# A change to a kernel

A Trainium2 kernel in raw Bass. Each change is traced through the code before it is run; then its result is given, and at the end why.

## The inputs

From the reference program:

~~~python
D_MODEL = 1024
BATCH = 1
SEQ = 1024
DEPTH = 2
DEC_BATCH = 8
DEC_SEQ = 16
PAST_LEN = 1024
CHUNK = 64
Q_BLOCK = 128
N_EVEN = (DEPTH + 1) // 2
N_ODD = DEPTH // 2
DN_ALPHA = (2.0 * DEPTH) ** 0.25
DN_BETA = (8.0 * DEPTH) ** -0.25
LN_EPS = 1e-5
NORM_EPS = 1e-6
ROPE_THETA = 500000.0
MLA_HEADS = 8
MLA_Q_LORA = 256
MLA_KV_LORA = 256
MLA_NOPE = 64
MLA_ROPE = 32
MLA_V = 64
MLA_SCALE = (MLA_NOPE + MLA_ROPE) ** -0.5
RET_HEADS = 8
RET_DK = 64
RET_DV = 64
RET_THETA = 10000.0
GLA_HEADS = 4
GLA_DK = 64
GLA_DV = 128
GLA_LOW_RANK = 16
GLA_GATE_NORM = 16.0
SWA_HEADS = 8
SWA_KV_HEADS = 2
SWA_GROUP = SWA_HEADS // SWA_KV_HEADS
SWA_HD = 64
WINDOW = 128
WINDOW_CHUNKS = WINDOW // CHUNK
SWA_ROT = SWA_HD // 4
SWA_SCALE = SWA_HD ** -0.5
D_FF = 2816
CONV_W = 3
EVEN_SIZES = (MLA_Q_LORA, MLA_KV_LORA, MLA_ROPE, RET_HEADS * RET_DK, RET_HEADS * RET_DK, RET_HEADS * RET_DV, RET_HEADS * RET_DV)
IN_EVEN = sum(EVEN_SIZES)
IN_ODD = sum(ODD_SIZES)
~~~

The reference program's inputs, by name, type and shape:

~~~text
x_prompt: float32 [1, 1024, 1024]
x_sample: float32 [8, 16, 1024]
cache_mla_ckv: float32 [1, 8, 1024, 256]
cache_mla_kpe: float32 [1, 8, 1024, 32]
state_ret: float32 [1, 8, 8, 64, 64]
state_gla: float32 [1, 8, 4, 64, 128]
cache_swa_k: float32 [1, 8, 128, 2, 64]
cache_swa_v: float32 [1, 8, 128, 2, 64]
state_ffn_conv: float32 [2, 8, 2, 5632]
w_in_even: float32 [1, 1024, 2592]
mla_q_norm: float32 [1, 256]
mla_w_uq: float32 [1, 256, 768]
mla_kv_norm: float32 [1, 256]
mla_w_ukv: float32 [1, 256, 1024]
ret_norm: float32 [1, 512]
w_out_even: float32 [1, 1024, 1024]
w_in_odd: float32 [1, 1024, 2320]
gla_w_a2: float32 [1, 16, 256]
gla_b_a: float32 [1, 256]
gla_norm: float32 [1, 512]
swa_sinks: float32 [1, 8]
w_out_odd: float32 [1, 1024, 1024]
ffn_w_up: float32 [2, 1024, 5632]
ffn_conv_w: float32 [2, 3, 5632]
ffn_conv_b: float32 [2, 5632]
ffn_w_down: float32 [2, 2816, 1024]
ln_mix_g: float32 [2, 1024]
ln_mix_b: float32 [2, 1024]
ln_ffn_g: float32 [2, 1024]
ln_ffn_b: float32 [2, 1024]
~~~

## The kernel

This version passes the check below. Parts that the changes do not touch are left out, as marked.

~~~python
from contextlib import contextmanager
import numpy as np
import concourse.bass as bass
from concourse import mybir
F = mybir.dt.float32
R = mybir.dt.float32r
ACT = mybir.ActivationFunctionType
ALU = mybir.AluOpType
AX = mybir.AxisListType
P = 128
D = 1024
KD = D // P
SEQ = 1024
TP = SEQ // P
NT = TP + 1
# ... lines 16 to 26 left out
FF = 2816
NJ = FF // P
# ... lines 29 to 31 left out
class Chain:
    def __init__(self, eng, sem):
        self.eng, self.sem, self.done, self.n, self.i, self.per = eng, sem, 0, 0, None, 0
    def __call__(self, ins):
        self.n += 1
        ins.then_inc(self.sem, 1)
        self.eng.wait_ge(self.sem, self.done + self.n + (0 if self.i is None else self.i * self.per))
    @contextmanager
    def loop(self, count, per):
        self.done, self.n, self.per = self.done + self.n, 0, per
        with self.eng.Fori(0, count) as i:
            self.i = i
            yield i
        assert self.n == per, (str(self.sem), "links in a turn:", self.n)
        self.done, self.n, self.i = self.done + count * per, 0, None
class Ctx:
    def __init__(self, nc, A):
        self.nc, self.A = nc, A
    def sb(self, name, shape, dt=F):
        return self.nc.alloc_sbuf_tensor(name, shape, dt)
    def sem(self, name):
        return self.nc.alloc_semaphore(name=name)
def one(ap, i):
    return ap[bass.ds(i, 1)].squeeze(0)
class Split:
    def __init__(self, c, name, n, width, src, ring=4, raw=None):
# ... lines 58 to 62 left out
        self.w_hi = c.sem(name + "_hi_done")
        self.w_split = [c.sem(f"{name}_split_{e}") for e in ("pool", "dve")]
    def load(self, sp, i=0, ks=None):
# ... lines 66 to 68 left out
    def make_hi(self, act, i=0, ks=None):
        for k in ks or range(self.n):
            act.wait_ge(self.ld[k % self.ring], i * (self.n // self.ring) * 16 + (k // self.ring + 1) * 16)
            self.c.nc.scalar.activation(self.hi[:, k, :], self.raw[:, k % self.ring, :], ACT.Copy).then_inc(self.w_hi, 1)
# ... lines 73 to 75 left out
    def make_lo(self, eng, ops, half, i=0, ks=None):
        for k in ks or range(half, self.n, 2):
            eng.wait_ge(self.w_hi, i * self.n + k + 1)
            ops.tensor_tensor(self.lo[:, k, :], self.raw[:, k % self.ring, :],
                              self.hi[:, k, :].bitcast(F), ALU.subtract).then_inc(self.w_split[half], 1)
# ... lines 81 to 91 left out
        last = mm3(c.nc, out, (c.xTh[:, k, xs], c.xTl[:, k, xs]), (w.hi[:, k, cols], w.lo[:, k, cols]),
                   k == 0, k == KD - 1)
    return last
def phase_latents(c, M):
    nc, A, PS = c.nc, c.A, c.PS
# ... lines 97 to 100 left out
    xl, xh = c.sem("x_chunk_loaded"), c.sem("x_chunk_hi")
    xl = [xl] + [c.sem(f"x_chunk_loaded{k}") for k in range(1, KD)]
    xs_ = c.sem("x_chunk_split")
    ms = c.sem("masks_loaded")
# ... lines 105 to 109 left out
    prj, ev, tr, tev, kp = (c.sem("lat_" + s) for s in ("projected", "evacuated", "transposed", "latT_ready", "kpe_projected"))
    rs_in, rs_out, nd, ld, outs, dch, ach = (c.sem("lat_" + s) for s in
                                       ("squares", "rstd", "normed", "consts", "stored", "dve", "act"))
    with nc.Block() as block:
        @block.sync
        def _(sp):
            for k in range(KD):
                sp.dma_start(raw[:, k, :], A["xT"][:, k * TOK:(k + 1) * TOK]).then_inc(xl[k], 16)
                w.load(sp, ks=(k,))
            sp.dma_start(c.ident[:], A["ident"]).then_inc(ms, 16)
            sp.dma_start(c.masks[:], A["masks"]).then_inc(ms, 16)
            sp.dma_start(nrm[:], A["lat_norm"].partition_broadcast(P)).then_inc(ld, 16)
            sp.dma_start(M.T[64:128, :], A["kpe_tab"]).then_inc(ld, 16)
            sp.wait_ge(nd, 1)
            sp.dma_start(A["o_ckv_p"].rearrange("(t p) c -> p t c", p=P), lat[:, 0:TP, 256:512]).then_inc(outs, 16)
            sp.dma_start(A["o_ckv_s"], lat[:, TP, 256:512]).then_inc(outs, 16)
            sp.wait_ge(kp, 4)
            sp.dma_start(A["o_kpe"], M.KT[64:96, :]).then_inc(outs, 16)
            sp.wait_ge(outs, 48)
            sp.wait_ge(ms, 32)
        @block.gpsimd
        def _(pool):
            w.free_slots(pool)
            w.make_lo(pool, nc.gpsimd, 0)
        @block.tensor
        def _(pe):
            for k in range(KD):
                pe.wait_ge(xs_, k + 1)
                w.wait(pe, k)
                for t in range(WAVE):
                    ts = slice(t * P, (t + 1) * P)
# ... lines 141 to 143 left out
            for t in range(WAVE, NT):
                if t >= 8:
                    pe.wait_ge(ev, t - 7)
                project_tile(c, pe, w, t, PS[:, t % 8, :], slice(0, 512)).then_inc(prj, 1)
# ... lines 148 to 163 left out
        def _(act):
            for k in range(KD):
                act.wait_ge(xl[k], 16)
                nc.scalar.activation(c.xTh[:, k, :], raw[:, k, :], ACT.Copy).then_inc(xh, 1)
                w.make_hi(act, ks=(k,))
            for t in range(NT):
                act.wait_ge(prj, t + 1)
                for s in range(2):
                    if t or s:
                        act.wait_ge(ach, 2 * t + s)
                    nc.scalar.activation(sq[:], PS[:, t % 8, s * 256:(s + 1) * 256], ACT.Square,
                                         accum_out=ss[:, 2 * t + s:2 * t + s + 1]).then_inc(ach, 1)
                nc.scalar.activation(lat[:, t, :], PS[:, t % 8, :], ACT.Copy).then_inc(ev, 1)
            act.wait_ge(rs_in, 1)
            nc.scalar.activation(ss[:], ss[:], ACT.Ln).then_inc(ach, 1)
            act.wait_ge(ach, 2 * NT + 1)
            nc.scalar.activation(ss[:], ss[:], ACT.Exp, scale=-0.5).then_inc(rs_out, 1)
            for t in range(NT):
                act.wait_ge(tr, t + 1)
                nc.scalar.activation(M.latT[:, :, t * P:(t + 1) * P],
                                     PS[:, 6 + t % 2, :].rearrange("p (q n) -> p q n", q=4), ACT.Copy).then_inc(tev, 1)
        @block.vector
        def _(dve):
            link = Chain(dve, dch)
            for k in range(KD):
                dve.wait_ge(xh, k + 1)
                nc.vector.tensor_tensor(c.xTl[:, k, :], raw[:, k, :], c.xTh[:, k, :].bitcast(F), ALU.subtract).then_inc(xs_, 1)
# ... lines 191 to 194 left out
            nc.vector.tensor_scalar(ss[:], ss[:], 1.0 / 256, NORM_EPS, ALU.mult, ALU.add).then_inc(rs_in, 1)
# ... lines 196 to 210 left out
    link(nc.vector.tensor_reduce(out=mx, in_=scores, axis=AX.X, op=ALU.max))
    return nc.vector.tensor_scalar(nm, mx, -scale, None, ALU.mult)
def phase_mla_prompt(c, M):
    nc, A, PS = c.nc, c.A, c.PS
# ... lines 215 to 227 left out
    (wvl, wla, wlb, vp, vr, prj, ca, cd, kcp, ap_, ar, sc, nms, ex, tr, ptd, pta, pv, ow, dch) = (c.sem("mla_" + s) for s in names)
# ... lines 229 to 238 left out
    with nc.Block() as block:
        @block.gpsimd
        def _(pool):
            pool.sem_inc(ap_, 2)
            pool.sem_inc(ow, 1)
        @block.sync
        def _(sp):
            sp.dma_start(M.wuv[:], A["w_uv"]).then_inc(wvl, 16)
            sp.dma_start(M.rows[:], A["mla_rows"]).then_inc(wvl, 16)
            with sp.Fori(0, MLA_H // 2) as r:
                for x in range(2):
                    h = 2 * r + x
                    sp.wait_ge(ap_, h + 1)
                    sp.dma_start(wq[:, x], one(A["w_uq"], h)).then_inc(wl[x], 16)
                    sp.dma_start(wk[:, x], one(A["w_uk"], h)).then_inc(wl[x], 16)
                    sp.dma_start(wkT[:, x], one(A["w_ukT"], h)).then_inc(wl[x], 16)
# ... lines 255 to 338 left out
        def _(act):
            for t in range(TP):
                act.wait_ge(vp, t + 1)
                nc.scalar.activation(V[:, t, :], PS[:, t % 2, :], ACT.Copy).then_inc(vr, 1)
            with act.Fori(0, MLA_H // 2) as r:
# ... lines 344 to 351 left out
                def absorbed(x):
                    act.wait_ge(ap_, 2 * r + x + 3)
                    nc.scalar.activation(M.qabs[:, :, bass.ds(2 * r + x, 1), :].squeeze(2),
                                         PS[:, 7 if x else 5, 0:256].rearrange("p (s n) -> p s n", s=2), ACT.Copy).then_inc(ar, 1)
# ... lines 356 to 365 left out
                for u in range(U):
# ... lines 367 to 373 left out
                    if i >= 4:
                        act.wait_ge(tr, U * r + u + 1)
                        nc.scalar.activation(PTs[:, u % 2, 4:i + 1, :], PS[:, 5, 0:(i - 3) * P].rearrange("p (b n) -> p b n", n=P),
                                             ACT.Copy).then_inc(pta, 1)
# ... lines 378 to 418 left out
def phase_mla_sample(c, M):
    nc, A, PS = c.nc, c.A, c.PS
# ... lines 421 to 433 left out
    (kl0, kl1, ol_, vl, qd, sc, nms, ex, tr, pt, pv, orr, otr, otd, uv, dch) = (c.sem("ms_" + s) for s in names)
    rcd = c.sem("ms_reciprocal")
    kl = (kl0, kl1)
    scored = PS[:, 0:3, :].rearrange("p b n -> p (b n)")[:, 0:NK * P]
    def ge(eng, sem, v):
        if not isinstance(v, int) or v > 0:
            eng.wait_ge(sem, v)
# ... lines 441 to 450 left out
    with nc.Block() as block:
        @block.gpsimd
        def _(pool):
            for started in (otr, otd):
                pool.sem_inc(started, 1)
            pool.dma_start(ckv[:], A["c_ckv"][0]).then_inc(vl, 16)
            with pool.Fori(0, NB - 1) as b:
                pool.wait_ge(pv, b + 1)
                pool.dma_start(ckv[:], one(A["c_ckv"], b + 1)).then_inc(vl, 16)
        @block.sync
        def _(sp):
            sp.dma_start(M.KT[96:97, 0:NB * P], A["mla_own"]).then_inc(ol_, 16)
            def load(b, s):
                sp.dma_start(ckvT[:, s], one(A["c_ckvT"], b)).then_inc(kl[s], 16)
                sp.dma_start(kpeT[s][64:96, 0:PAST], one(A["c_kpeT"], b)).then_inc(kl[s], 16)
            load(0, 0)
            load(1, 1)
            with sp.Fori(0, NB // 2 - 1) as r:
                for s in range(2):
                    sp.wait_ge(sc, 2 * r + s + 1)
                    load(2 * r + 2 + s, s)
# ... lines 472 to 512 left out
        def _(act):
            def step(b, s, now, last1, last2):
                if now:
                    act.wait_ge(nms, b + 1)
                    nc.scalar.activation(Pb[:, s, :], scored, ACT.Exp, bias=nm[:, s:s + 1], scale=MLA_SCALE, accum_out=rs[:, s:s + 1]).then_inc(ex, 1)
                if last1:
                    act.wait_ge(tr, b)
                    nc.scalar.activation(PTs[:, 1 - s, 4:NK, :], PS[:, 4:6, :].rearrange("p b n -> p (b n)")[:, 0:(NK - 4) * P]
                                         .rearrange("p (b n) -> p b n", n=P), ACT.Copy).then_inc(pt, 1)
                if last2:
                    act.wait_ge(otr, b)
                    for q in range(2):
                        last = nc.scalar.activation(olT[:, q, :, bass.ds((b - 2) * ST, ST)],
                                                    PS[:, 7, q * P:(q + 1) * P].rearrange("p (h t) -> p h t", h=MLA_H), ACT.Copy)
                    last.then_inc(otd, 1)
            slots(act, step)
        @block.vector
        def _(dve):
# ... lines 531 to 536 left out
            def step(b, s, now, last1, last2):
                if now:
                    dve.wait_ge(sc, b + 1)
                    nc.vector.tensor_reduce(out=mx[:, s:s + 1], in_=scored, axis=AX.X, op=ALU.max).then_inc(dch, 1)
                    dve.wait_ge(dch, b + 1)
# ... lines 542 to 559 left out
def phase_linear(c, ret, G=None):
    nc, A, PS = c.nc, c.A, c.PS
# ... lines 562 to 594 left out
    (cl, prj, qkr, vgr, tr, qkT, sc, ptr, kv, sr, pv, orr, sti, sto, td, vmr, s0l, outs, s1r, dch, ach, qz, s0f, scr) = (c.sem(f"{tag}_{s}") for s in names)
    sgr = c.sem(tag + "_gate_scaled")
# ... lines 597 to 601 left out
    with nc.Block() as block:
        @block.sync
        def _(sp):
            sp.dma_start(nrm[:], A[tag + "_norm"].partition_broadcast(P)).then_inc(cl, 16)
            if ret:
                sp.dma_start(rC[:], A["ret_cos"]).then_inc(cl, 16)
                sp.dma_start(rS[:], A["ret_sin"]).then_inc(cl, 16)
                sp.dma_start(rp[:], A["ret_pow"]).then_inc(cl, 16)
                sp.dma_start(rG[:], A["ret_decay"]).then_inc(cl, 16)
            w.load(sp)
            def turn(i, more):
# ... lines 613 to 622 left out
                if ret:
                    for h in range(2):
                        sp.dma_start(one(A["o_ret_p"], 2 * i + h), S[64 * h:64 * h + 64, TP % 3, 64 * h:64 * h + 64]).then_inc(outs, 16)
                else:
                    sp.dma_start(one(A["o_gla_p"], i), S[:, TP % 3, :]).then_inc(outs, 16)
                sp.wait_ge(s1r, i + 2)
                if ret:
                    for h in range(2):
                        sp.dma_start(A["o_ret_s"][:, bass.ds(2 * i + h, 1)].squeeze(1).rearrange("b k v -> k b v"),
                                     SN[64 * h:64 * h + 64, :, 64 * h:64 * h + 64]).then_inc(outs, 16)
                else:
                    sp.dma_start(A["o_gla_s"][:, bass.ds(i, 1)].squeeze(1).rearrange("b k v -> k b v"), SN[:]).then_inc(outs, 16)
# ... lines 635 to 637 left out
            sp.wait_ge(outs, 16 * N_OUT * TURNS + 1)
        @block.gpsimd
        def _(pool):
# ... lines 641 to 647 left out
            pool.wait_ge(cl, 80 if ret else 16)
            def turn(i, more):
                pool.wait_ge(vgr, 9 * i + 9)
                for b in range(NB):
                    dst = vm[:, b, :].rearrange("p (h d) -> p h d", h=2) if ret else vm[:, b, :]
# ... lines 653 to 664 left out
        def _(pe):
            with pe.Fori(0, TURNS) as i:
# ... lines 667 to 708 left out
                for s in range(NT + 3):
                    if s < NT:
# ... lines 711 to 715 left out
                        project_tile(c, pe, w, s, PS[:, bank(s), 0:W], slice(0, W), i).then_inc(prj, 1)
# ... lines 717 to 725 left out
        def _(act):
            act.wait_ge(qz, 1)
            w.make_hi(act)
            def turn(i, more):
                act.wait_ge(td, i + 1)
                for s in range(NT + 3):
                    if s < NT:
# ... lines 733 to 735 left out
                        nc.scalar.activation(values(s), src.rearrange("p (h d) -> p h d", h=2) if ret else src, ACT.Copy).then_inc(vgr, 1)
                    if 0 <= s - 1 < NT:
# ... lines 738 to 742 left out
                        if ret:
                            nc.scalar.activation(QK[:, t % 3], PS[:, 2, 0:2 * P].rearrange("p (q n) -> p q n", q=2), ACT.Copy).then_inc(qkT, 1)
                        else:
                            nc.scalar.activation(QK[:, t % 3, 0, :], PS[0:64, 2, 0:P], ACT.Copy)
                            nc.scalar.activation(QK[:, t % 3, 1, :], PS[64:128, 2, 0:P], ACT.Copy).then_inc(qkT, 1)
                    if 0 <= s - 3 < NT:
                        t = s - 3
                        act.wait_ge(pv, 9 * i + t + 1)
                        nc.scalar.activation(os_[:, t, :], PS[:, 5, 0:P], ACT.Copy).then_inc(orr, 1)
# ... lines 752 to 759 left out
        def _(dve):
            link = Chain(dve, dch)
            w.make_lo(dve, nc.vector, 1)
            dve.wait_ge(cl, 80 if ret else 16)
            def turn(i, more):
# ... lines 765 to 785 left out
                def mask_and_state(t):
# ... lines 787 to 801 left out
                    else:
                        dve.wait_ge(kv, 9 * i + 9)
                        dve.wait_ge(s0l, 16 * HH * (i + 1))
                        dve.wait_ge(outs, 16 * N_OUT * i + 1)
# ... lines 806 to 815 left out
                dve.wait_ge(outs, 16 * N_OUT * i + 1)
# ... lines 817 to 848 left out
def phase_gates(c, G):
    nc, A, PS = c.nc, c.A, c.PS
# ... lines 851 to 856 left out
    (cl, prj, gr, on, lg, gt, su, srd, dn, dch, ach, _) = (c.sem("gate_" + s) for s in names)
    with nc.Block() as block:
        @block.sync
        def _(sp):
            sp.dma_start(wa[:], A["w_a2b"]).then_inc(cl, 16)
            w.load(sp)
            sp.wait_ge(cl, 16)
        @block.gpsimd
        def _(pool):
            w.free_slots(pool)
            w.make_lo(pool, nc.gpsimd, 0)
            nc.gpsimd.memset(gaT[:], 1.0).then_inc(on, 1)
        @block.tensor
        def _(pe):
# ... lines 871 to 876 left out
            pe.wait_ge(cl, 16)
# ... lines 878 to 896 left out
        def _(act):
            w.make_hi(act)
            act.wait_ge(on, 1)
            for q in range(3):
                act.wait_ge(prj, q + 1)
                nc.scalar.activation(gaT[0:16, q * GRP:(q + 1) * GRP], PS[0:16, q, 0:GRP], ACT.Copy).then_inc(gr, 1)
            act.wait_ge(lg, 1)
            af = a[:].rearrange("p t n -> p (t n)")
            nc.scalar.activation(af, lgp, ACT.Abs).then_inc(ach, 1)
            act.wait_ge(ach, 1)
            nc.scalar.activation(af, af, ACT.Exp, scale=-1.0).then_inc(ach, 1)
            act.wait_ge(ach, 2)
            nc.scalar.activation(af, af, ACT.Ln, bias=1.0).then_inc(ach, 1)
            act.wait_ge(su, 1)
            eB = G.eB[:].rearrange("p t n -> p (t n)")
            eN = G.eN[:].rearrange("p t n -> p (t n)")
            act.wait_ge(dn, 1)
            nc.scalar.activation(eB, a[:].rearrange("p t n -> p (t n)"), ACT.Exp)
            nc.scalar.activation(eN, a[:].rearrange("p t n -> p (t n)"), ACT.Exp, scale=-1.0)
            nc.scalar.activation(G.dec[:], PS[0:64, 0, 0:96], ACT.Exp)
            nc.scalar.activation(G.decs[:], PS[0:64, 1, 0:32], ACT.Exp)
        @block.vector
        def _(dve):
            link = Chain(dve, dch)
            w.make_lo(dve, nc.vector, 1)
            dve.wait_ge(lg, 1)
            dve.wait_ge(ach, 1)
            gf = g[:].rearrange("p t n -> p (t n)")
            af = a[:].rearrange("p t n -> p (t n)")
            link(nc.vector.tensor_scalar(gf, lgp, 0.0, None, ALU.min))
            dve.wait_ge(ach, 3)
            link(nc.vector.tensor_tensor(gf, gf, af, ALU.subtract))
            nc.vector.tensor_scalar(gf, gf, 1.0 / 16.0, None, ALU.mult).then_inc(gt, 1)
            dve.wait_ge(su, 1)
            nc.vector.tensor_scalar(af, lgp, -80.0, 80.0, ALU.max, ALU.min).then_inc(dn, 1)
def phase_swa(c):
    nc, A, PS = c.nc, c.A, c.PS
# ... lines 934 to 952 left out
    (cl, chl, prj, qkr, vr, tr, qkT, sc, nms, ex, ptt, ptr, pta, pv, ow, outs, dch, cpy, ko) = (c.sem("swa_" + s) for s in names)
# ... lines 954 to 959 left out
    with nc.Block() as block:
        @block.sync
        def _(sp):
            w.load(sp)
            sp.dma_start(tab[:], A["swa_tab"]).then_inc(cl, 16)
            sp.dma_start(sk[:], A["sinks"].partition_broadcast(P)).then_inc(cl, 16)
            sp.dma_start(QT[HD:HD + 8].rearrange("p s h n -> p (s h n)"), A["swa_q_rows"]).then_inc(cl, 16)
            sp.dma_start(KT[HD:HD + 8, :], A["swa_k_rows"]).then_inc(cl, 16)
            sp.dma_start(cK[HD:HD + 8, :], A["swa_c_rows"]).then_inc(cl, 16)
            for n in ("k", "v"):
                sp.dma_start(A[f"o_swa_{n}_old"], A[f"c_swa_{n}_old"]).then_inc(cpy, 16)
            with sp.Fori(0, 2) as i:
                sp.wait_ge(pv, UN * i + 1)
                sp.dma_start(cK[0:HD, :], one(A["c_swa_kT"], i)).then_inc(chl, 16)
                sp.dma_start(cV[:], one(A["c_swa_v"], i)).then_inc(chl, 16)
            sp.wait_ge(outs, 64 + 1)
            sp.wait_ge(cpy, 32)
        @block.gpsimd
        def _(pool):
            for started in (pv, qkT, ow, prj, outs):
                pool.sem_inc(started, 1)
            w.free_slots(pool)
            w.make_lo(pool, nc.gpsimd, 0)
        @block.tensor
        def _(pe):
            with pe.Fori(0, 2) as i:
# ... lines 986 to 1056 left out
                for s in range(SLOTS):
                    if s == 1:
                        pe.wait_ge(cl, 80)
# ... lines 1060 to 1079 left out
        def _(act):
            w.make_hi(act)
            with act.Fori(0, 2) as i:
                act.wait_ge(outs, 32 * i + 1)
# ... lines 1084 to 1095 left out
                for s in range(SLOTS):
                    if s < NT:
                        act.wait_ge(prj, 9 * i + s + 2)
                        nc.scalar.activation(v[:, s, :], PS[:, s % 2, 320:384], ACT.Copy).then_inc(vr, 1)
                    if 0 <= s - 1 < NT:
                        t = s - 1
                        act.wait_ge(tr, 9 * i + t + 1)
                        if t == 0:
                            act.wait_ge(cl, 80)
                        for odd in range(2):
                            nc.scalar.activation(QT[0:HD, slot(t), odd::2, :], PS[64 * odd:64 * odd + 64, 2, 0:2 * P].rearrange("p (q n) -> p q n", q=2), ACT.Copy)
                        nc.scalar.activation(KT[0:HD, t * P:(t + 1) * P], PS[0:64, 3, 0:P], ACT.Copy).then_inc(qkT, 1)
# ... lines 1108 to 1111 left out
                    if s == FIRST:
                        act.wait_ge(ko, 2 * i + 2)
                        act.wait_ge(vr, 9 * i + 9)
                        act.dma_start(one(A["o_swa_k"], i), kro[:]).then_inc(outs, 16)
                        act.dma_start(one(A["o_swa_v"], i), v[:, TP - 1:NT, :]).then_inc(outs, 16)
                    if 0 <= s - FIRST - 1 < 4:
                        n = TP + s - FIRST - 1
                        act.wait_ge(ptt, UN * i + n + 1)
                        nc.scalar.activation(PTs[:, n % 2, 4:NK, :], PS[:, 4:6, :].rearrange("p b n -> p (b n)")[:, 0:(NK - 4) * P]
                                             .rearrange("p (b n) -> p b n", n=P), ACT.Copy).then_inc(pta, 1)
        @block.vector
        def _(dve):
            link = Chain(dve, dch)
            w.make_lo(dve, nc.vector, 1)
            dve.wait_ge(cl, 80)
            with link.loop(2, 104) as i:
                hs = lambda ap: ap.unsqueeze(1).broadcast_to([P, 5, ap.shape[-1]])
                def rotate(t):
                    dve.wait_ge(vr, 9 * i + t + 1)
                    src = PS[:, t % 2, 0:320].rearrange("p (h d) -> p h d", h=5)
                    dst = qk[:, t % 3, :].rearrange("p (h d) -> p h d", h=5)
# ... lines 1133 to 1138 left out
                    if t >= TP - 1:
                        if t == TP - 1:
                            dve.wait_ge(outs, 32 * i + 1)
# ... lines 1142 to 1192 left out
class Norm:
    def __init__(self, c, tag, gain, bias):
# ... lines 1195 to 1200 left out
        self.ep, self.var, self.std, self.rs, self.nd, self.gd, self.xr = (c.sem(tag + s) for s in names)
# ... lines 1202 to 1210 left out
    def root(self, act, t):
        if t == 0:
            act.wait_ge(self.ep, 1)
        act.wait_ge(self.var, t + 1)
        v = self.mv[:, t % 2, 1:2]
        self.nc.scalar.activation(v, v, ACT.Sqrt, bias=self.eps[:]).then_inc(self.std, 1)
# ... lines 1217 to 1222 left out
    def normalise(self, act, t):
        act.wait_ge(self.rs, t + 1)
        x = self.c.XM[:, t, :]
        self.nc.scalar.activation(x, x, ACT.Identity, bias=self.nb[:, t % 2:t % 2 + 1], scale=self.mv[:, t % 2, 1:2]).then_inc(self.nd, 1)
    def scale(self, pool, t):
        pool.wait_ge(self.nd, t + 1)
        x = self.c.XM[:, t, :]
        self.nc.gpsimd.tensor_tensor(x, x, self.gain, ALU.mult).then_inc(self.gd, 1)
    def add_bias(self, dve, t):
        dve.wait_ge(self.gd, t + 1)
        x = self.c.XM[:, t, :]
        self.nc.vector.tensor_tensor(x, x, self.bias, ALU.add).then_inc(self.xr, 1)
def phase_mix_out(c, layer):
    nc, A, PS = c.nc, c.A, c.PS
    tag = f"mo{layer}_"
    w = Split(c, tag + "w", KD, D, lambda i, k: A[f"w_out{layer}"][k])
    xin, gb = w.raw[:, 0:2, :], w.raw[:, 2:4, :]
    norm = Norm(c, tag, gb[:, 0, :], gb[:, 1, :])
# ... lines 1241 to 1244 left out
    (gl, xl, xu, mt, mh, ml, om, xt, xh, xlo, dch) = (c.sem(tag + s) for s in names)
    xl = (xl, c.sem(tag + "x_loaded1"))
    resid = A["x_in"] if layer == 0 else A["x1"]
    flat = lambda a, b: PS[:, a:b, :].rearrange("p b n -> p (b n)")
    with nc.Block() as block:
        @block.sync
        def _(sp):
            w.load(sp)
            for t in range(NT):
                if t < 2:
                    sp.wait_ge(w.w_split[t], 6)
                if t >= 2:
                    sp.wait_ge(xu, t - 1)
                sp.dma_start(xin[:, t % 2, :], resid[t]).then_inc(xl[t % 2], 16)
                if t == 1:
                    for half, n in enumerate(("ln_mix_g", "ln_mix_b")):
                        w.wait(sp, 6 + half)
                        sp.dma_start(gb[:, half, :], A[n][layer].partition_broadcast(P)).then_inc(gl, 16)
        @block.gpsimd
        def _(pool):
            w.free_slots(pool)
            w.make_lo(pool, nc.gpsimd, 0)
            pool.wait_ge(gl, 32)
            for t in range(NT):
                norm.scale(pool, t)
        @block.tensor
        def _(pe):
# ... lines 1272 to 1277 left out
            def x_t(t):
                pe.wait_ge(norm.xr, t + 1)
                if t:
                    pe.wait_ge(xlo, t)
                for k in range(KD):
                    last = nc.tensor.transpose(PS[:, 6 + k // 4, (k % 4) * P:(k % 4 + 1) * P], c.XM[:, t, k * P:(k + 1) * P], c.ident[:])
                last.then_inc(xt, 1)
            mix_t(0)
            for t in range(NT):
# ... lines 1287 to 1289 left out
                for half in range(2):
                    cs = slice(half * 512, half * 512 + 512)
                    for k in range(KD):
                        if t == 0:
                            w.wait(pe, k)
                        last = mm3(nc, PS[:, 2 + 2 * (t % 2) + half, :], (mTh[:, t % 2, k, :], mTl[:, t % 2, k, :]), (w.hi[:, k, cs], w.lo[:, k, cs]),
                                   k == 0, k == KD - 1)
                    if half == 0 and t + 1 < NT:
                        mix_t(t + 1)
                last.then_inc(om, 1)
                if t >= 2:
                    x_t(t - 2)
            x_t(NT - 2)
            x_t(NT - 1)
        @block.scalar
        def _(act):
            def mix_hi(t):
                act.wait_ge(mt, t + 1)
                if t >= 2:
                    act.wait_ge(om, t - 1)
                nc.scalar.activation(mTh[:, t % 2].rearrange("p k n -> p (k n)"), flat(0, 2), ACT.Copy).then_inc(mh, 1)
            def x_hi(t):
                act.wait_ge(xt, t + 1)
                nc.scalar.activation(c.xTh[:, :, t * P:(t + 1) * P], flat(6, 8).rearrange("p (k n) -> p k n", n=P), ACT.Copy).then_inc(xh, 1)
                nc.scalar.activation(c.XM[:, t, :], c.XM[:, t, :], ACT.Copy, scale=ALPHA)
            mix_hi(0)
            w.make_hi(act)
            for t in range(NT):
                if t + 1 < NT:
                    mix_hi(t + 1)
                if t >= 3:
                    x_hi(t - 3)
                norm.root(act, t)
                norm.normalise(act, t)
            for t in range(NT - 3, NT):
                x_hi(t)
        @block.vector
        def _(dve):
            link = Chain(dve, dch)
            norm.set_eps(dve)
            def mix_lo(t):
                dve.wait_ge(mh, t + 1)
                nc.vector.tensor_tensor(mTl[:, t % 2].rearrange("p k n -> p (k n)"), flat(0, 2), mTh[:, t % 2].rearrange("p k n -> p (k n)").bitcast(F),
                                        ALU.subtract).then_inc(ml, 1)
            def x_lo(t):
                dve.wait_ge(xh, t + 1)
                ts = slice(t * P, (t + 1) * P)
                nc.vector.tensor_tensor(c.xTl[:, :, ts], flat(6, 8).rearrange("p (k n) -> p k n", n=P), c.xTh[:, :, ts].bitcast(F),
                                        ALU.subtract).then_inc(xlo, 1)
            mix_lo(0)
            w.make_lo(dve, nc.vector, 1)
            for t in range(NT):
# ... lines 1342 to 1345 left out
                if t >= 1:
                    norm.add_bias(dve, t - 1)
                dve.wait_ge(om, t + 1)
                dve.wait_ge(xl[t % 2], 16 * (t // 2 + 1))
                link(nc.vector.scalar_tensor_tensor(c.XM[:, t, :], xin[:, t % 2, :], ALPHA, flat(2 + 2 * (t % 2), 4 + 2 * (t % 2)), ALU.mult, ALU.add))
                dve.sem_inc(xu, 1)
                norm.stats(dve, link, t)
                norm.rstd(dve, link, t)
            x_lo(NT - 3)
            norm.add_bias(dve, NT - 1)
            x_lo(NT - 2)
            x_lo(NT - 1)
def phase_ffn(c, layer):
    nc, A, PS = c.nc, c.A, c.PS
    tag = f"ff{layer}_"
    wraw = c.sb(tag + "wraw", [P, 2, D])
    whi = c.sb(tag + "whi", [P, 2, KD, P], R)
    wlo = c.sb(tag + "wlo", [P, 2, KD, P], R)
    draw = c.sb(tag + "draw", [P, D])
    dhi = c.sb(tag + "dhi", [P, 2, D], R)
    dlo = c.sb(tag + "dlo", [P, 2, D], R)
    u = c.sb(tag + "u", [P, 2, UW])
    cv = c.sb(tag + "c", [P, 2, UW])
    gf = c.sb(tag + "g", [P, TOK])
    gh = c.sb(tag + "gh", [P, 2, TOK], R)
    gl = c.sb(tag + "gl", [P, 2, TOK], R)
# ... lines 1372 to 1377 stand in the diff
    lab = (la, lb)
    def ge(eng, sem, v):
        if not isinstance(v, int) or v > 0:
            eng.wait_ge(sem, v)
    def chunks(eng, step):
        step(0, 0)
        with eng.Fori(0, (NJ - 2) // 2) as r:
            step(2 * r + 1, 1)
            step(2 * r + 2, 0)
        step(NJ - 1, 1)
    def pick(ap, j):
        return ap[j] if isinstance(j, int) else one(ap, j)
    def cols(j, a, n):
        return slice(j * a, j * a + n) if isinstance(j, int) else bass.ds(j * a, n)
    with nc.Block() as block:
        @block.sync
        def _(sp):
            def step(j, par):
                for ab in range(2):
                    ge(sp, us, 2 * j + ab - 1)
                    sp.dma_start(wraw[:, ab, :], pick(A["w_up"][layer, :, ab], j)).then_inc(lab[ab], 16)
                if isinstance(j, int) and j == 0:
                    sp.dma_start(cw[:], A["conv_w"][layer]).then_inc(cl, 16)
                    sp.dma_start(old[:], A["conv_old"][layer]).then_inc(cl, 16)
# ... lines 1402 to 1410 stand in the diff
                pool.sem_inc(started, 1)
            def split_up(j, ab):
                pool.wait_ge(uh, 2 * j + ab + 1)
                nc.gpsimd.tensor_tensor(wlo[:, ab].rearrange("p k n -> p (k n)"), wraw[:, ab, :],
                                        whi[:, ab].rearrange("p k n -> p (k n)").bitcast(F), ALU.subtract).then_inc(us, 1)
            def step(j, par):
                for ab in range(2):
                    ge(pool, cvd, 2 * j + ab - 1)
                    halo = u[:, ab, US:].rearrange("p (b t) -> p b t", b=NB)[:, :, 0:2]
                    nc.gpsimd.tensor_copy(halo, old[:, ab, cols(j, 16, 16)].rearrange("p (b t) -> p b t", b=NB)).then_inc(hl, 1)
                pool.wait_ge(dh, j + 1)
                nc.gpsimd.tensor_tensor(dlo[:, par, :], draw[:], dhi[:, par, :].bitcast(F), ALU.subtract).then_inc(dsp, 1)
                for ab in range(2):
                    pool.wait_ge(ur, 6 * j + 3 * ab + 3)
                    keep = new[:, ab, cols(j, 18, 18)]
                    nc.gpsimd.tensor_copy(keep[:, 0:2], u[:, ab, SEQ:SEQ + 2])
                    nc.gpsimd.tensor_copy(keep[:, 2:18].rearrange("p (b t) -> p b t", b=NB),
                                          u[:, ab, US:].rearrange("p (b t) -> p b t", b=NB)[:, :, ST:ST + 2]).then_inc(sk, 1)
                    if not isinstance(j, int) or j + 1 < NJ:
                        split_up(j + 1, ab)
                pool.wait_ge(ghd, j + 1)
                nc.gpsimd.tensor_tensor(gl[:, par, :], gf[:], gh[:, par, :].bitcast(F), ALU.subtract).then_inc(gs, 1)
            nc.gpsimd.memset(u[:, :, 0:2], 0.0)
            split_up(0, 0)
# ... lines 1435 to 1440 stand in the diff
                for ab in range(2):
                    pe.wait_ge(us, 2 * j + ab + 1)
                    for q in range(3):
                        ge(pe, ur, 6 * j + 3 * ab + q - 2)
                        xs = slice(q * GRP, (q + 1) * GRP)
                        for k in range(KD):
# ... lines 1447 to 1453 stand in the diff
                    ge(pe, ad, 9 * j + max(t - 1, 0) + 1)
                    a = tuple(g[:, par, t * P:(t + 1) * P] for g in (gh, gl))
                    for half in range(2):
# ... lines 1457 to 1462 stand in the diff
                down(2 * r, 0)
                up(2 * r + 2)
# ... lines 1465 to 1471 stand in the diff
                act.wait_ge(lab[ab], 16 * j + 16)
                ge(act, um, 6 * j + 3 * ab - 3)
                nc.scalar.activation(whi[:, ab].rearrange("p k n -> p (k n)"), wraw[:, ab, :], ACT.Copy).then_inc(uh, 1)
            def step(j, par):
                act.wait_ge(ld, 16 * j + 16)
                ge(act, dm, 9 * j - 9 + 1)
                nc.scalar.activation(dhi[:, par, :], draw[:], ACT.Copy).then_inc(dh, 1)
                for ab in range(2):
                    ge(act, cvd, 2 * j + ab - 1)
                    ge(act, sk, 2 * j + ab - 1)
                    for q in range(3):
                        act.wait_ge(um, 6 * j + 3 * ab + q + 1)
                        if q < 2:
                            last = nc.scalar.activation(u[:, ab, 2 + q * GRP:2 + (q + 1) * GRP], PS[:, q, 0:GRP], ACT.Copy)
                        else:
                            nc.scalar.activation(u[:, ab, 2 + 2 * GRP:US], PS[:, 2, 0:SEQ - 2 * GRP], ACT.Copy)
                            last = nc.scalar.activation(u[:, ab, US:].rearrange("p (b t) -> p b t", b=NB)[:, :, 2:],
                                                        PS[:, 2, SEQ - 2 * GRP:GRP].rearrange("p (b t) -> p b t", b=NB), ACT.Copy)
# ... lines 1490 to 1493 left out
                    nc.scalar.activation(cv[:, ab, 2:], u[:, ab, 2:], ACT.Identity, bias=cw[:, ab, cols4(j, 3)], scale=cw[:, ab, cols4(j, 2)]).then_inc(c0, 1)
                    if not isinstance(j, int) or j + 1 < NJ:
                        hi_up(j + 1, ab)
                act.wait_ge(cvd, 2 * j + 1)
                nc.scalar.activation(cv[:, 0, 2:], cv[:, 0, 2:], ACT.Silu).then_inc(si, 1)
                act.wait_ge(gr, j + 1)
                nc.scalar.activation(gh[:, par, :], gf[:], ACT.Copy).then_inc(ghd, 1)
            def cols4(j, n):
                return slice(4 * j + n, 4 * j + n + 1) if isinstance(j, int) else bass.ds(4 * j + n, 1)
            hi_up(0, 0)
# ... lines 1504 to 1509 stand in the diff
                return slice(4 * j + n, 4 * j + n + 1) if isinstance(j, int) else bass.ds(4 * j + n, 1)
            def conv(j, ab):
                dve.wait_ge(c0, 2 * j + ab + 1)
                nc.vector.scalar_tensor_tensor(cv[:, ab, 2:], u[:, ab, 1:UW - 1], cw[:, ab, col4(j, 1)], cv[:, ab, 2:], ALU.mult, ALU.add).then_inc(dch, 1)
                dve.wait_ge(dch, 2 * j + ab + 1)
                nc.vector.scalar_tensor_tensor(cv[:, ab, 2:], u[:, ab, 0:UW - 2], cw[:, ab, col4(j, 0)], cv[:, ab, 2:], ALU.mult, ALU.add).then_inc(cvd, 1)
            def gate(j):
                dve.wait_ge(si, j + 1)
                dve.wait_ge(cvd, 2 * j + 2)
# ... lines 1519 to 1522 left out
            def add(j, t, par):
                dve.wait_ge(dm, 9 * j + t + 2)
                b = 3 + 2 * ((t + par) % 2)
                nc.vector.tensor_tensor(c.XM[:, t, :], c.XM[:, t, :], PS[:, b:b + 2, :].rearrange("p b n -> p (b n)"), ALU.add).then_inc(ad, 1)
            def step(j, par):
                conv(j, 0)
                for t in range(NT):
                    add(j - 1, t, 1 - par)
                conv(j, 1)
                gate(j)
            conv(0, 0)
            conv(0, 1)
            gate(0)
            with dve.Fori(0, (NJ - 2) // 2) as r:
                step(2 * r + 1, 1)
                step(2 * r + 2, 0)
            conv(NJ - 1, 0)
            conv(NJ - 1, 1)
            add(NJ - 2, 0, 0)
            add(NJ - 2, 1, 0)
# ... lines 1543 to 1610 stand in the diff
    pass
def build(nc, A, mask_columns, stages=99):
    c = Ctx(nc, A)
    c.at = mask_columns
    c.xTh = c.sb("xT_hi", [P, KD, TOK], R)
    c.xTl = c.sb("xT_lo", [P, KD, TOK], R)
    c.XM = c.sb("x_or_mix", [P, NT, D])
    c.ident = c.sb("ident", [P, P])
    c.PS = nc.alloc_psum_tensor("psum", [P, 8, 512], F)
    c.masks = c.sb("masks", list(A["masks"].shape))
    def run(phase, *args):
        with nc.cleanup_on_exit():
            phase(c, *args)
    with nc.cleanup_on_exit():
# ... lines 1625 to 1629 left out
        run(phase_latents, M)
        M.rows = c.sb("mla_rows", list(A["mla_rows"].shape))
        M.qabs = c.sb("q_abs", [P, 2, MLA_H, P])
        M.qpe = c.sb("q_pe", [P, MLA_H, P])
        M.wuv = c.sb("w_uv", [P, 2, 512])
        if stages > 1:
            run(phase_mla_prompt, M)
        if stages > 2:
            run(phase_mla_sample, M)
    if stages > 3:
        run(phase_linear, True)
    if stages > 4:
# ... lines 1642 to 1649 stand in the diff
            G.eB = c.sb("gla_eB", [P, NT, 256])
            G.eN = c.sb("gla_eN", [P, NT, 256])
            G.dec = c.sb("gla_dec", [64, 96])
            G.decs = c.sb("gla_decs", [64, 32])
            run(phase_gates, G)
            run(phase_linear, False, G)
    if stages > 8:
        run(phase_swa)
# ... lines 1658 to 1664 stand in the diff
    return np.cos(ang).astype(np.float32), np.sin(ang).astype(np.float32)
def constants():
    tok = np.arange(P)
    pos = np.concatenate([np.arange(SEQ), np.tile(PAST + np.arange(ST), NB)])
    stream = tok // ST
    out = {"ident": np.eye(P, dtype=np.float32)}
    m = {}
    tri = (tok[:, None] <= tok[None, :]).astype(np.float32)
    m["TRI"] = tri
# ... lines 1674 to 1694 left out
    for e in range(2):
        for half in range(2):
            qr[2 * e + half, e] = tok // 64 == half
# ... lines 1698 to 1714 left out
    for kind, (local, length) in enumerate(((tok, P), (tok % ST, ST))):
# ... lines 1716 to 1724 left out
def layout(x):
    f = {n: np.asarray(a) for n, a in x.items()}
    out = {}
    xs = np.concatenate([f["x_prompt"].reshape(SEQ, D), f["x_sample"].reshape(P, D)])
    out["x_in"] = xs.reshape(NT, P, D)
# ... lines 1730 to 1734 left out
    parts = [we[:, 544 + 512 * n:544 + 512 * (n + 1)].reshape(D, 4, P) for n in range(4)]
# ... lines 1736 to 1803 left out
def kernel(**inputs):
# ... lines 1805 to 1809 left out
    A = {n[3:]: nc.dram_tensor(n, a.shape, mybir.dt.from_np(a.dtype), kind="ExternalInput").ap() for n, a in arrays.items()}
    for n, shape in OUTPUTS.items():
        A[n] = nc.dram_tensor(n, shape, F, kind="ExternalOutput").ap()
    A["x1"] = nc.dram_tensor("x_between_layers", (NT, P, D), F, kind="Internal").ap()
# ... lines 1814 to 1816 left out
~~~

## The check

Each version is built for the chip and then run in the instruction-level simulator with its race detector on. The run must end, and the outputs must be finite and agree with the reference within bounds. A version can fail by a data race, a semaphore race, a deadlock, NaN or inf, wrong values, a read of memory that it has not written, or a refusal by the build. The simulator fills memory that was never written with NaN and refuses most reads of bytes that still belong to an earlier tile. The race detector takes semaphore waits and drains, with what follows from them, as order. Queue order serves between TensorE's matmuls and transposes, except in the row-tile case below; on another engine it does not order a compute instruction's write after an earlier compute instruction's read, whatever the distance. It also counts as data races, when nothing orders them, two engines on one PSUM bank and 32-partition quadrant, reads included; two matmuls from different row tiles of one tiling mode into one bank and quadrant; and two Pool instructions in which different Q7 cores both read or both write the same 16 partitions, the cores being counted from each operand's start partition. A wait on an engine's compute instruction covers its earlier compute instructions. Most reads of SBUF or PSUM bytes last written under another tensor's name are refused, padding included.

## Change 1, to the kernel above

~~~diff
--- before.py
+++ after.py
@@ -1372,6 +1372,12 @@
     cw = c.sb(tag + "cw", [P, 2, NJ * 4])
     old = c.sb(tag + "old", [P, 2, NJ * 16])
     new = c.sb(tag + "new", [P, 2, NJ * 18])
+    gb = wraw
+    norm = Norm(c, tag, gb[:, 0, :], gb[:, 1, :])
+    gbl, xt, xh, xlo, nch = (c.sem(tag + s) for s in ("gb_loaded", "x_transposed", "xT_hi", "xT_ready", "dve_norm"))
+    dst = A["x1"] if layer == 0 else A["o_y"]
+    more = layer == 0
+    x_bank = PS[:, 0:2, :].rearrange("p b n -> p (b n)").rearrange("p (k n) -> p k n", n=P)
     names = ("consts", "a_loaded", "b_loaded", "d_loaded", "up_hi", "up_split", "d_hi", "d_split", "up_done", "u_ready", "c0_ready", "conv_done",
              "halo_ready", "state_kept", "silu_done", "g_ready", "g_hi", "g_split", "down_done", "added", "stored", "dve")
     (cl, la, lb, ld, uh, us, dh, dsp, um, ur, c0, cvd, hl, sk, si, gr, ghd, gs, dm, ad, outs, dch) = (c.sem(tag + s) for s in names)
@@ -1402,9 +1408,15 @@
                 ge(sp, dsp, j)
                 sp.dma_start(draw[:], pick(A["w_down"][layer], j)).then_inc(ld, 16)
             chunks(sp, step)
+            sp.wait_ge(us, 2 * NJ)
+            for half, n in enumerate(("ln_ffn_g", "ln_ffn_b")):
+                sp.dma_start(gb[:, half, :], A[n][layer].partition_broadcast(P)).then_inc(gbl, 16)
             sp.wait_ge(sk, 2 * NJ)
             sp.dma_start(A["o_conv"][layer], new[:]).then_inc(outs, 16)
-            sp.wait_ge(outs, 16)
+            for t in range(NT):
+                sp.wait_ge(norm.xr, t + 1)
+                sp.dma_start(dst[t], c.XM[:, t, :]).then_inc(outs, 16)
+            sp.wait_ge(outs, 16 * (NT + 1))
         @block.gpsimd
         def _(pool):
             for started in (ad, dm):
@@ -1435,6 +1447,9 @@
             split_up(0, 1)
             pool.wait_ge(cl, 32)
             chunks(pool, step)
+            pool.wait_ge(gbl, 32)
+            for t in range(NT):
+                norm.scale(pool, t)
         @block.tensor
         def _(pe):
             def up(j):
@@ -1447,7 +1462,14 @@
                             last = mm3(nc, PS[:, q, 0:GRP], (whi[:, ab, k, :], wlo[:, ab, k, :]), (c.xTh[:, k, xs], c.xTl[:, k, xs]),
                                        k == 0, k == KD - 1)
                         last.then_inc(um, 1)
-            def down(j, par):
+            def x_t(t):
+                pe.wait_ge(norm.xr, t + 1)
+                if t:
+                    pe.wait_ge(xlo, t)
+                for k in range(KD):
+                    last = nc.tensor.transpose(PS[:, k // 4, (k % 4) * P:(k % 4 + 1) * P], c.XM[:, t, k * P:(k + 1) * P], c.ident[:])
+                last.then_inc(xt, 1)
+            def down(j, par, then=None):
                 pe.wait_ge(gs, j + 1)
                 pe.wait_ge(dsp, j + 1)
                 for t in range(NT):
@@ -1457,6 +1479,8 @@
                         cs = slice(half * 512, half * 512 + 512)
                         last = mm3(nc, PS[:, 3 + 2 * ((t + par) % 2) + half, :], a, (dhi[:, par, cs], dlo[:, par, cs]), True, True)
                     last.then_inc(dm, 1)
+                    if more and then and t >= 3:
+                        then(t - 3)
             up(0)
             with pe.Fori(0, (NJ - 2) // 2) as r:
                 up(2 * r + 1)
@@ -1465,7 +1489,10 @@
                 down(2 * r + 1, 1)
             up(NJ - 1)
             down(NJ - 2, 0)
-            down(NJ - 1, 1)
+            down(NJ - 1, 1, x_t)
+            if more:
+                for t in range(NT - 3, NT):
+                    x_t(t)
         @block.scalar
         def _(act):
             def hi_up(j, ab):
@@ -1504,6 +1531,13 @@
             hi_up(0, 1)
             act.wait_ge(cl, 32)
             chunks(act, step)
+            for t in range(NT + 3):
+                if more and t >= 3:
+                    act.wait_ge(xt, t - 2)
+                    nc.scalar.activation(c.xTh[:, :, (t - 3) * P:(t - 2) * P], x_bank, ACT.Copy).then_inc(xh, 1)
+                if t < NT:
+                    norm.root(act, t)
+                    norm.normalise(act, t)
         @block.vector
         def _(dve):
             def col4(j, n):
@@ -1543,68 +1577,19 @@
             gate(NJ - 1)
             for t in range(2, NT):
                 add(NJ - 2, t, 0)
-            for t in range(NT):
-                add(NJ - 1, t, 1)
-def phase_ffn_norm(c, layer):
-    nc, A, PS = c.nc, c.A, c.PS
-    tag = f"fn{layer}_"
-    gb = c.sb(tag + "gb", [P, 2, D])
-    norm = Norm(c, tag, gb[:, 0, :], gb[:, 1, :])
-    names = ("consts", "x_transposed", "xT_hi", "xT_ready", "dve", "stored")
-    (cl, xt, xh, xlo, dch, outs) = (c.sem(tag + s) for s in names)
-    dst = A["x1"] if layer == 0 else A["o_y"]
-    flat = lambda a, b: PS[:, a:b, :].rearrange("p b n -> p (b n)")
-    more = layer == 0
-    with nc.Block() as block:
-        @block.sync
-        def _(sp):
-            sp.dma_start(gb[:, 0, :], A["ln_ffn_g"][layer].partition_broadcast(P)).then_inc(cl, 16)
-            sp.dma_start(gb[:, 1, :], A["ln_ffn_b"][layer].partition_broadcast(P)).then_inc(cl, 16)
-            for t in range(NT):
-                sp.wait_ge(norm.xr, t + 1)
-                sp.dma_start(dst[t], c.XM[:, t, :]).then_inc(outs, 16)
-            sp.wait_ge(outs, 16 * NT)
-        @block.gpsimd
-        def _(pool):
-            pool.wait_ge(cl, 32)
-            for t in range(NT):
-                norm.scale(pool, t)
-        if more:
-            @block.tensor
-            def _(pe):
-                for t in range(NT):
-                    pe.wait_ge(norm.xr, t + 1)
-                    if t >= 2:
-                        pe.wait_ge(xlo, t - 1)
-                    for k in range(KD):
-                        last = nc.tensor.transpose(PS[:, 2 * (t % 2) + k // 4, (k % 4) * P:(k % 4 + 1) * P], c.XM[:, t, k * P:(k + 1) * P], c.ident[:])
-                    last.then_inc(xt, 1)
-        @block.scalar
-        def _(act):
-            for t in range(NT + 3):
-                if more and t >= 3:
-                    s = t - 3
-                    act.wait_ge(xt, s + 1)
-                    nc.scalar.activation(c.xTh[:, :, s * P:(s + 1) * P], flat(2 * (s % 2), 2 * (s % 2) + 2).rearrange("p (k n) -> p k n", n=P),
-                                         ACT.Copy).then_inc(xh, 1)
-                if t < NT:
-                    norm.root(act, t)
-                    norm.normalise(act, t)
-        @block.vector
-        def _(dve):
-            link = Chain(dve, dch)
+            link = Chain(dve, nch)
             norm.set_eps(dve)
             for t in range(NT + 3):
                 if t < NT:
+                    add(NJ - 1, t, 1)
+                    dve.wait_ge(ad, 9 * (NJ - 1) + t + 2)
                     norm.stats(dve, link, t)
                 if 2 <= t < NT + 2:
                     norm.add_bias(dve, t - 2)
                 if more and t >= 3:
-                    s = t - 3
-                    ts = slice(s * P, (s + 1) * P)
-                    dve.wait_ge(xh, s + 1)
-                    nc.vector.tensor_tensor(c.xTl[:, :, ts], flat(2 * (s % 2), 2 * (s % 2) + 2).rearrange("p (k n) -> p k n", n=P),
-                                            c.xTh[:, :, ts].bitcast(F), ALU.subtract).then_inc(xlo, 1)
+                    ts = slice((t - 3) * P, (t - 2) * P)
+                    dve.wait_ge(xh, t - 2)
+                    nc.vector.tensor_tensor(c.xTl[:, :, ts], x_bank, c.xTh[:, :, ts].bitcast(F), ALU.subtract).then_inc(xlo, 1)
                 if t < NT:
                     norm.rstd(dve, link, t)
 class Bag:
@@ -1642,8 +1627,6 @@
         run(phase_mix_out, 0)
     if stages > 5:
         run(phase_ffn, 0)
-    if stages > 6:
-        run(phase_ffn_norm, 0)
     if stages > 7:
         with nc.cleanup_on_exit():
             G = Bag()
@@ -1658,7 +1641,6 @@
     if stages > 9:
         run(phase_mix_out, 1)
         run(phase_ffn, 1)
-        run(phase_ffn_norm, 1)
 def rope_angles(pos, dim, theta):
     inv = (np.float32(1.0) / (np.float32(theta) ** (np.arange(0, dim, 2, dtype=np.float32) / np.float32(dim)))).astype(np.float32)
     ang = pos.astype(np.float32)[:, None] * inv[None, :]
~~~

### Trace

1. The diff in order.
- phase_ffn head: `gb = wraw`, a `Norm` on its two halves, semaphores gbl, xt, xh, xlo, nch, and `x_bank` over PSUM banks 0 and 1.
- Sync: waits us, loads gain and bias into wraw, then stores nine XM tiles; outs target is 160.
- Pool: waits gbl 32, then nine `norm.scale`.
- Tensor: `x_t` transposes into banks 0 and 1, called inside the last `down` for t >= 3 and three times after it.
- Scalar: a 12-trip loop of xTh copies, root and normalise.
- Vector: the last adds are merged into the norm loop, with a wait on ad.
- phase_ffn_norm and its two calls are removed.

2. Can the gain and bias load overwrite weights still being read? `sp.wait_ge(us, 2 * NJ)` asks for 44. `split_up` runs for j = 0..21 and ab = 0, 1, which is 44 increments, the last inside Pool's step 20. Each split reads wraw after `pool.wait_ge(uh, 2 * j + ab + 1)`, so the ScalarE read of wraw precedes it. No load of a 23rd chunk exists. The overwrite is ordered, and SP depends on nothing later to reach it.

3. Who writes gb before its readers? Both halves of width 1024 are loaded, each adding 16 to gbl. Pool waits 32, the sum of both, so partial completion of either DMA cannot satisfy it. The bytes stay under the name wraw. VectorE reads the bias after `gd`, which Pool raises after the gbl wait. Both readers are covered.

4. PSUM banks. `up` writes banks 0..2; `down` writes 3 + 2*((t+par)%2) + half, so 3..6. The first x_t follows `pe.wait_ge(gs, 22)`. That gs comes from Pool after ghd 22, which ScalarE raises after its copies out of banks 0..2 for chunk 21. Hence no reader remains when x_t(0) writes. VectorE adds touch only 3..6 while x_t runs.

5. Reuse of the single x_bank. x_t(1) waits xlo 1, raised by the subtraction that reads banks 0 and 1 after `dve.wait_ge(xh, 1)`. That xh is the ScalarE copy out of the same banks. x_t(4) waits xlo 4; x_t(8) waits xlo 8. ScalarE and VectorE reads never overlap each other, because VectorE waits xh first. The one-deep ring is closed by xlo.

6. Does the one-deep ring deadlock against the adds? Base of chunk 21: 9*21 = 189.
- PE tile 3 waits ad 189+2+1 = 192, the started 1, 189 old adds and adds 0, 1. It then runs x_t(0), which needs xr 1. VectorE trip 2 gives it: add 2 needs dm of tile 2, issued earlier, then add_bias(0).
- VectorE trip 3 needs dm of tile 3, present; add_bias(1); then xh 1. ScalarE trip 3 waits xt 1, which x_t(0) provides.
- PE tile 4 needs adds 0..2, then x_t(1) needs xr 2 and xlo 1, both from VectorE trip 3.
- Trip 8: PE tile 8 needs adds 0..6; x_t(5) needs xr 6 and xlo 5, both from trip 7. VectorE trip 8 takes dm of tile 8, add_bias(6), then xh 6 from x_t(5).
- Tail: x_t(6) needs xr 7 and xlo 6 (trip 8), x_t(7) needs 8 and 7 (trip 9), x_t(8) needs 9 and 8 (trip 10). Trip 11 takes xh 9.
No cycle appears.

7. Does VectorE's own wait on ad have the right count? After add(21, t) ad is 1 + 189 + t + 1 = 191 + t, and the wait is 9*21 + t + 2 = 191 + t. It needs every increment so far, the Pool one included, so no alternative increment meets it. The Trainium skill warns that consecutive VectorE operations do not make a read-after-write safe; this wait supplies the order before `norm.stats` reads XM[t].

8. Does add(21, t) read XM[t] from add(20, t) without a wait? `down(21)` starts only after ad 190, all old adds, and add(21, t) waits dm from it. That closes the question.

9. The mv and nb slots alternate by t % 2. The printed root(t) runs on ScalarE after normalise(t-1). The lines of stats and rstd are left out. Their order on VectorE is stats(t), add_bias(t-2), subtraction, rstd(t). stats(2) follows add_bias(0) only on the next line, so could it overwrite slot 0 while normalise(0) reads it? root(1) and its std follow normalise(0) on ScalarE, and rstd(1) works from that std by its printed purpose; the wait itself is unprinted. The removed loop has this exact order and the same ScalarE order, so merging removes no edge between them.

10. xTh and xTl are overwritten in this phase. Are the chunk 21 matmuls done? ScalarE writes xTh after xt 1, raised by PE after up(21). The skill says matmuls complete in program order, so the wait covers them. VectorE writes xTl after xh. Both overwrites are safe.

11. XM. ScalarE normalises after rs, Pool scales after nd, VectorE adds bias after gd; transpose and DMA both only read after xr. For layer 1, `more` is false: x_t is never called and no xt or xh wait is issued. SP's final outs value is 16 for o_conv plus 9*16, 160, matching `16 * (NT + 1)`, so x1 has landed before the later mix phase reads it.

12. Removed waits and placement. The old phase boundary ordered adds before stats and up before the transposes; steps 4, 7 and 10 replace it. nch starts at zero and serves `link` alone, apart from dch with its loop counts. set_eps precedes the loop and root(0) waits ep. Operands are legal: Pool touches only SBUF, the transpose is fp32 into fp32 PSUM, and x_bank reshapes 1024 columns to 8 by 128.

13. Space and names. Only Norm's small statistics tiles are new, since gb reuses wraw; mask width is unseen, so no total is formed. Norm's names are left out, so a clash with the ff tag cannot be tested. About 34 semaphores are listed here against the 256 on the core, of which some are reserved.

14. Weighing. No fault follows from the printed lines. The riskiest new access is x_t(t) overwriting banks 0 and 1 inside the last `down`; `pe.wait_ge(xlo, t)` and, for the first, the gs 22 wait close it. The residual doubt is unseen Norm lines and SBUF margin. The forecast is a pass.

Verdict before the run: it passes the check (chance of passing: 87 in 100).

### Result

The version passed the check.

## Why change 1 passed

A near version deadlocked:

~~~text
DeadlockException: Deadlock detected!
simulate(): machine quiescent with 61 timeline(s) still parked — deadlock:
  core 0 I-5273: parked on SemWait { wait: SyncWait { sync_type: semaphore, id: 106, ant_name: Some("ff0_x_ready"), wait_mode: sem_ge_imm, wait_value: Some(3), wait_reg: None }, receive_overhead_ns: 0 }
  core 0 I-5488: parked on SemWait { wait: SyncWait { sync_type: semaphore, id: 104, ant_name: Some("ff0_normed"), wait_mode: sem_ge_imm, wait_value: Some(4), wait_reg: None }, receive_overhead_ns: 35 }
[cut]
~~~

From that version to this one:

~~~diff
--- before.py
+++ after.py
@@ -1463,5 +1463,12 @@
                                        k == 0, k == KD - 1)
                         last.then_inc(um, 1)
-            def down(j, par):
+            def x_t(t):
+                pe.wait_ge(norm.xr, t + 1)
+                if t:
+                    pe.wait_ge(xlo, t)
+                for k in range(KD):
+                    last = nc.tensor.transpose(PS[:, k // 4, (k % 4) * P:(k % 4 + 1) * P], c.XM[:, t, k * P:(k + 1) * P], c.ident[:])
+                last.then_inc(xt, 1)
+            def down(j, par, then=None):
                 pe.wait_ge(gs, j + 1)
                 pe.wait_ge(dsp, j + 1)
@@ -1473,4 +1480,6 @@
                         last = mm3(nc, PS[:, 3 + 2 * ((t + par) % 2) + half, :], a, (dhi[:, par, cs], dlo[:, par, cs]), True, True)
                     last.then_inc(dm, 1)
+                    if more and then and t >= 3:
+                        then(t - 3)
             up(0)
             with pe.Fori(0, (NJ - 2) // 2) as r:
@@ -1481,13 +1490,8 @@
             up(NJ - 1)
             down(NJ - 2, 0)
-            down(NJ - 1, 1)
+            down(NJ - 1, 1, x_t)
             if more:
-                for t in range(NT):
-                    pe.wait_ge(norm.xr, t + 1)
-                    if t:
-                        pe.wait_ge(xlo, t)
-                    for k in range(KD):
-                        last = nc.tensor.transpose(PS[:, k // 4, (k % 4) * P:(k % 4 + 1) * P], c.XM[:, t, k * P:(k + 1) * P], c.ident[:])
-                    last.then_inc(xt, 1)
+                for t in range(NT - 3, NT):
+                    x_t(t)
         @block.scalar
         def _(act):
~~~

The easiest break is the VectorE loop, which interleaves `add(NJ - 1, t, 1)` with the `xTl` subtraction. In trip 3 it waits `xh` 1, so `add` of tile 4 must wait for the first transpose. PE in turn paces `down` by `ge(pe, ad, 9 * j + max(t - 1, 0) + 1)`.

The near version issues every transpose after the whole last `down`. With j = 21, tile 6 waits `ad` 195: the started 1, 189 older adds and adds 0 to 4. VectorE has done adds 0 to 3, giving 194, and is held at `xh` 1. ScalarE is held at `xt` 1 in its trip 3, and PE cannot reach the transposes.

The message fits. `ff0_x_ready` stops short of 3, because `add_bias(2)` belongs to trip 4; that waiter is likely the SP store. `ff0_normed` stops short of 4, because `normalise(3)` follows ScalarE's `xt` wait; that waiter is likely Pool. The waits on `ad`, `xt` and `xh` are not in the printed part.

Here `if more and then and t >= 3:` issues `x_t(0)` after tile 3, and each later transpose up to `x_t(5)` one tile further on. Each needs only adds that PE's completed tiles allow. The deciding rule comes from the code: a queue stops at an unmet wait, so no cycle may run through PE's order.

On a chip. No chip run of this version is shown, and a pass in the simulator leaves that open.

The trace in hindsight. The forecast was right. Step 6 decided it: it walked PE, VectorE and ScalarE through tiles 3, 4 and 8 and the tail, and its counts hold on recount (192 for tile 3, adds 0 to 6 for tile 8). One clause of step 9 is backwards: it says that `stats(2)` follows `add_bias(0)`, while in the code, and in the order the step itself lists, `stats(2)` is issued just before it; the step's question and its answer rest on the right order. Step 9 leaned on the unprinted wait in `rstd` and on the removed loop's order; step 13 left Norm's names and the space total open. The pass settles both doubts for the simulator and build. Step 14 named the bank overwrite as the riskiest access; the near run shows the placement of the transposes was at least as delicate, and step 6 had covered it.

To carry over. When a following phase is merged into the tail of a paced producer loop, and the consumer engine interleaves freeing the producer's buffers with waits on later work of the same producer queue, count tile by tile whether that later work is issued before the producer needs the next free buffer.
